# A change to a kernel

A Trainium2 kernel in raw Bass. Each change is traced through the code before it is run; then its result is given, and at the end why.

## The inputs

From the reference program:

~~~python
D_MODEL = 2048
BATCH = 1
SEQ = 256
DEPTH = 4
N_MIXERS = 4
N_SSD = (DEPTH + 3) // 4
N_FOX = (DEPTH + 2) // 4
N_MLA = (DEPTH + 1) // 4
N_S5 = DEPTH // 4
ALPHA = (2.0 * DEPTH) ** 0.25
BETA = (8.0 * DEPTH) ** -0.25
LN_EPS = 1e-5
RMS_EPS = 1e-6
Q_BLOCK = 128
SSD_EXPAND = 2
SSD_D_INNER = SSD_EXPAND * D_MODEL
SSD_HEADDIM = 64
SSD_HEADS = SSD_D_INNER // SSD_HEADDIM
SSD_GROUPS = 8
SSD_STATE = 128
SSD_CONV = 4
SSD_CHUNK = 128
SSD_CONV_DIM = SSD_D_INNER + 2 * SSD_GROUPS * SSD_STATE
SSD_IN_DIM = SSD_D_INNER + SSD_CONV_DIM + SSD_HEADS
DT_PROJ_SCALE = 0.1
FOX_HEADS = 16
FOX_HEAD_DIM = D_MODEL // FOX_HEADS
FOX_WIDTH = FOX_HEADS * FOX_HEAD_DIM
FOX_IN_DIM = 4 * FOX_WIDTH + FOX_HEADS
FGATE_PROJ_SCALE = 0.1
MLA_HEADS = 16
MLA_Q_RANK = 512
MLA_KV_RANK = 512
MLA_NOPE = 128
MLA_ROPE = 64
MLA_V = 128
MLA_WIDTH = MLA_HEADS * MLA_V
MLA_IN_DIM = MLA_Q_RANK + MLA_KV_RANK + MLA_ROPE + MLA_WIDTH
ROPE_BASE = 10000.0
S5_WIDTH = D_MODEL
S5_GROUP = 16
def setup_inputs(seed=0):
    out = dict(first_inputs(seed))
    for name, value in second_inputs(seed + 1).items():
        if name != "x":
            out[name + "_2"] = value
    return out
def setup_inputs(seed=0):
    import zlib
    import numpy as np
    out = dict(_drawn_inputs(seed))
    spreads = {}
    factors = {'ssd_conv_b': 5.59,
     'ssd_norm_w': 8.0,
     'mla_q_norm': 8.0,
     'mla_kv_norm': 8.0,
     's5_lambda_re': 64.0,
     's5_lambda_im': 64.0,
     's5_log_step': 64.0,
     's5_b_re': 64.0,
     's5_b_im': 64.0,
     's5_c_re': 64.0,
     's5_c_im': 64.0,
     's5_d': 6.666,
     's5_w_glu': 2.892,
     's5_b_glu': 8.0,
     'g_mix_2': 3.149,
     'diff_lambda_2': 4.531,
     'diff_subln_2': 5.566,
     'g_cross_2': 8.0,
     'g_mem_2': 8.0,
     'g_ffn_2': 4.094,
     'conv_b_2': 28.654,
     'g_final_2': 7.703}
    for name, (base, spread) in spreads.items():
        noise = np.random.default_rng([zlib.crc32(name.encode()), seed]).standard_normal(out[name].shape)
        drawn = base * np.exp(spread * noise) if base else spread * noise
        out[name] = jnp.asarray(drawn.astype(out[name].dtype))
    for name, factor in factors.items():
        out[name] = (out[name] * factor).astype(out[name].dtype)
    return out
~~~

## The kernel

This version passes the check below. Parts that the changes do not touch are left out, as marked.

~~~python
from contextlib import ExitStack
import numpy as np
import concourse.bass as bass
from concourse import mybir
F32 = mybir.dt.float32
F32R = mybir.dt.float32r
I32 = mybir.dt.int32
ACT = mybir.ActivationFunctionType
ALU = mybir.AluOpType
AX = mybir.AxisListType
P = 128
T = 256
# ... lines 13 to 153 left out
C_ID, C_TRI, C_TRIQ, C_ONES = 0, 128, 256, 384
# ... lines 155 to 160 left out
def shape_constants():
# ... lines 162 to 181 left out
    add = np.zeros((16, 512), np.float32)
    add[:10] = np.where(dist >= 0, 0, NEG)
    count = (dist >= 0) * ((dist <= 128) * 1 + (dist % 4 == 0) * 1 + (dist % 16 == 0) * 1)
    add[10:] = np.where(count > 0, np.log(np.maximum(count, 1)), NEG)
# ... lines 186 to 191 left out
    con, hot, add = shape_constants()
# ... lines 193 to 224 left out
class At:
    def __init__(self, first, step=0, it=None):
        self.first, self.step, self.it = first, step, it
# ... lines 228 to 234 left out
    def value(self):
        return self.first if self.it is None else self.it * self.step + self.first
def wait(engine, sem, at, k=0):
    at = at.plus(k) if isinstance(at, At) else At(at + k)
    if at.it is not None:
# ... lines 240 to 243 left out
class Claims:
    def __init__(self):
        self.used, self.local, self.step, self.it = [0, 0], [0, 0], (0, 0), None
    def loop(self, it, step, start=1):
        self.it, self.step, self.local, self.start = it, step, [0, 0], start
# ... lines 249 to 252 left out
    def claim(self, pair):
        if self.it is None:
# ... lines 255 to 261 left out
def program(nc, a, keep):
# ... lines 263 to 292 left out
    ident = con[:, C_ID:C_ID + P]
# ... lines 294 to 414 left out
    banks = keep.enter_context(nc.psum_tensor("banks", [P, 8, N], F32))
    bank = [banks[:, i, :] for i in range(8)]
# ... lines 417 to 424 left out
    slots_used = sem("slots_used")
# ... lines 426 to 433 left out
    xl_ready = sem("xl_ready")
# ... lines 435 to 562 left out
    def slot_width(n):
        i = n.first + n.step * (n.it is not None)
# ... lines 565 to 571 left out
    def split_high(act, n, early=False):
        if n.it is None and (n.first >= SLOTS or (n.first in EARLY and not early)):
# ... lines 574 to 578 left out
    def split_low(dve, n, early=False):
        if n.it is None and (n.first >= SLOTS or (n.first in EARLY and not early)):
# ... lines 581 to 596 left out
    def products(pe, n, chunks, width, pair, first, last, xh=XH, xl=XL, k0=0, cols=None, done=True, only=None,
                 tts=range(TT)):
# ... lines 599 to 636 left out
    def last_products(pe, claims, slot, i, source, chunks=4, begun=(0, 0, 0, 0)):
        for tt in range(TT):
            for c in range(4):
# ... lines 640 to 643 left out
                if tt == 1 and c == 2 and i is not None:
                    turn_groups(pe, i, source, 0, 2)
        if i is not None:
# ... lines 647 to 658 left out
    def first_products(pe, claims, n, width, pair, i, source):
        wait(pe, free[pair], claims.claim(pair))
        for s in range(2):
            pe.wait_ge(xl_ready, 8 * i + s + 1)
            products(pe, n.plus(s), 4, width, pair, s == 0, False, k0=4 * s, tts=(0,), done=False)
        turn_groups(pe, i, source, 4, 6)
        for s in range(2):
            pe.wait_ge(xl_ready, 8 * i + 4 + s + 1)
            products(pe, n.plus(s), 4, width, pair, s == 0, False, k0=4 * s, tts=(1,))
            turn_groups(pe, i, source, 6 + s, 7 + s)
        pe.wait_ge(xl_ready, 8 * i + 7)
        products(pe, n.plus(2), 4, width, pair, False, False, k0=8)
        pe.wait_ge(xl_ready, 8 * i + 8)
        products(pe, n.plus(3), 4, width, pair, False, True, k0=12)
    def add_half(dve, slot, tt, c):
        if tt == 0:
            half_count[0] += 1
            dve.wait_ge(half_done, half_count[0])
        else:
            dve.wait_ge(slots_used, slot + c + 1)
        at = acc[:, tt, c * N:c * N + N]
        ins = nc.vector.tensor_tensor(at, at, bank[c][:, :], ALU.add)
        if c % 2:
            ins.then_inc(free[c // 2], 1)
        dve.drain()
        nc.vector.bn_stats(stats[:, tt, c, :], at)
    half_count = [0]
    def add_out(dve, n, c, pair):
        wait(dve, slots_used, n, c + 1)
        for tt in range(TT):
            at = acc[:, tt, c * N:c * N + N]
            ins = nc.vector.tensor_tensor(at, at, pairs[pair][tt][:, :], ALU.add)
        ins.then_inc(free[pair], 1)
    def evacuate(act, dst, pair, n, width=N):
        wait(act, slots_used, n, 1)
        for tt in range(TT):
            ins = nc.scalar.activation(dst[:, tt, 0:width], pairs[pair][tt][:, 0:width], ACT.Copy)
        ins.then_inc(free[pair], 1)
    asked = {"act": 0, "pe": 0, "pow": 0}
    served_pe, served_act, served_pool = [0], [0], [0]
    def ask(kind):
        asked[kind] += 1
        return asked[kind]
    def narrow_products(pe, n, out):
        wait(pe, lo_ready, n, 1)
        place = n.first % PARTS
        wh = WH[:, place, :].rearrange("p (k n) -> p k n", k=KC)
        wl = WL[:, place, :].rearrange("p (k n) -> p k n", k=KC)
        for k in range(KC):
            nc.tensor.matmul(out, wh[:, k, :], XH[:, k, :], start=k == 0, stop=False)
# ... lines 709 to 714 stand in the diff
            if i == 0:
                pe.wait_ge(x_loaded[tt], 16)
                pe.wait_ge(ident_loaded, 16)
            else:
                pe.wait_ge(src_ready, 4 * turn_after[i] + 2 * tt + c // 8 + 1)
            wait(pe, xl_ready, 8 * i + q - 3)
            for k in range(4):
                ins = nc.tensor.transpose(bank[4 + q % 4][:, k * P:k * P + P],
                                          source[:, tt, (c + k) * P:(c + k + 1) * P], ident)
            ins.then_inc(xt_done, 1)
    def turn_high(act, i, lo=0, hi=8):
        for q in range(lo, hi):
            tt, c = q // 4, 4 * (q % 4)
            if i == 5:
                act.wait_ge(slots_used, CKV_SLOT + 2 * (q % 4) + 2)
            act.wait_ge(xt_done, 8 * i + q + 1)
            nc.scalar.activation(XH[:, c:c + 4, tt * P:tt * P + P],
                                 bank[4 + q % 4][:, :].rearrange("p (k t) -> p k t", k=4), ACT.Copy).then_inc(xh_ready, 1)
    def turn_low(dve, i, lo=0, hi=8):
        for q in range(lo, hi):
            tt, c = q // 4, 4 * (q % 4)
            dve.wait_ge(xh_ready, 8 * i + q + 1)
            at = (slice(None), slice(c, c + 4), slice(tt * P, tt * P + P))
            nc.vector.tensor_tensor(XL[at], bank[4 + q % 4][:, :].rearrange("p (k t) -> p k t", k=4),
                                    XH[at].bitcast(F32), ALU.subtract).then_inc(xl_ready, 1)
    def scale_residual(dve):
        for tt in range(TT):
            nc.vector.tensor_scalar(acc[:, tt, :], acc[:, tt, :], ALPHA, None, ALU.mult)
        dve.drain()
    turn_after = {0: 0, 1: 0, 2: 1, 3: 2, 4: 3, 5: 5, 6: 6, 7: 7}
    HALVES = [(tt, slice(h * D // 2, (h + 1) * D // 2)) for tt in range(TT) for h in range(2)]
    def statistics(dve, source, c):
        dve.drain()
        for tt in range(TT):
            nc.vector.bn_stats(stats[:, tt, c, :], source[:, tt, c * N:c * N + N])
    def last_out(dve, slot, i, norm, begun=False):
        if not begun:
            split_low(dve, At(slot + LEAD))
        for c in range(4):
            add_half(dve, slot, 0, c)
        norm(dve, 0)
        for c in range(3):
            add_half(dve, slot, 1, c)
        if i is not None:
            turn_low(dve, i, 0, 2)
        add_half(dve, slot, 1, 3)
        norm(dve, 1)
        if i is not None:
# ... lines 763 to 768 left out
    def last_splits(act, slot, i, begun=False):
# ... lines 770 to 772 left out
        if i is not None:
            turn_high(act, i, 0, 2)
        split_high(act, At(slot + 2 + LEAD))
        if i is not None:
            turn_high(act, i, 2, 4)
        split_high(act, At(slot + 3 + LEAD))
        if i is not None:
# ... lines 780 to 796 left out
            dve.wait_ge(pow_done, ask("pow"))
            for at in halves:
                nc.vector.scalar_tensor_tensor(acc[:, tt, at], acc[:, tt, at], powout[:, tt:tt + 1], offs[:, at],
                                               ALU.mult, ALU.add).then_inc(src_ready, 1)
        return norm
    def rms_norm(r, source, target):
        def norm(dve, tt, of=stats):
            aggregate(dve, tt, of)
            one = slice(tt, tt + 1)
            nc.vector.tensor_tensor(powin[:, one], mv[:, tt, 0:1], mv[:, tt, 0:1], ALU.mult)
            dve.drain()
            nc.vector.scalar_tensor_tensor(powin[:, one], powin[:, one], RMS_EPS, mv[:, tt, 1:2], ALU.add,
                                           ALU.add).then_inc(pow_asked, 1)
            dve.wait_ge(norm_loaded, norm_count[r])
            dve.wait_ge(pow_done, ask("pow"))
            for t, at in HALVES:
                if t == tt:
                    nc.vector.scalar_tensor_tensor(target[:, tt, at], source[:, tt, at], powout[:, one], gain[:, at],
                                                   ALU.mult, ALU.mult).then_inc(src_ready, 1)
        return norm
    def power(pool, count, lo=0, hi=TT):
        wait(pool, pow_asked, count)
        nc.gpsimd.tensor_tensor(powout[:, lo:hi], powin[:, lo:hi], con[:, C_NHALF:C_NHALF + hi - lo],
                                ALU.pow).then_inc(pow_done, 1)
    def norm_powers(pool, slot=None, r=None):
        for tt in range(TT):
            served_pool[0] += 1
            power(pool, served_pool[0], tt, tt + 1)
            if tt == 0 and slot is not None:
                first_lows(pool, slot, r)
    LAYER_NORMS = (1, 2, 3, 5)
    norm_count = {}
    loads = 0
    for r in range(1, 10):
        loads += 32 if r in LAYER_NORMS else 16
        norm_count[r] = loads
    def load_norm(pool, r):
        if r > 1:
            pool.wait_ge(src_ready, 4 * (r - 1))
        pool.dma_start(gain[:, :], a["gains"][r - 1, :].partition_broadcast(P)).then_inc(norm_loaded, 16)
        if r in LAYER_NORMS:
            pool.dma_start(offs[:, :], a["ln_b"][LAYER_NORMS.index(r), :].partition_broadcast(P)).then_inc(norm_loaded, 16)
    def ssd_tensor(pe, claims):
        def turn_rows():
            pe.wait_ge(dt_rows, 1)
            for i, rows in enumerate((dtT, acsT, eaT)):
                for c in range(TT):
                    at = (i * TT + c) * 64
                    ins = nc.tensor.transpose(bank[6][:, at:at + 64], rows[:, c * P:c * P + P], ident[0:64, 0:64])
            ins.then_inc(dt_turned, 1)
        def turn_out(g):
            wait(pe, normed, g, 1)
            for k in range(4):
                for tt in range(TT):
                    ins = nc.tensor.transpose(bank[6 + k // 2][:, (k % 2) * T + tt * P:(k % 2) * T + tt * P + P],
                                              yn[:, tt, k * P:k * P + P], ident)
            ins.then_inc(yt_done, 1)
        def diagonal(g, c):
            wait(pe, m_ready, g.times(4), 2 * c + 2)
            wait(pe, xdt_ready, g, 1)
            if c == 1:
                wait(pe, state_ready, g, 1)
            for e in range(E8):
                ins = nc.tensor.matmul(bank[4 + c][:, e * 64:e * 64 + 64], em[:, c, e, :],
                                       xdt[:, c, e * 64:e * 64 + 64], start=True, stop=True)
            ins.then_inc(ydiag_done, 1)
        def group(g, n, first, last):
            if not first:
                turn_out(g.plus(-1))
            wait(pe, free[1], claims.claim(1))
            for s in range(4):
                products(pe, n.plus(s), 4, N, 1, s == 0, s == 3, k0=4 * s)
            if first:
                turn_rows()
            wait(pe, free[0], claims.claim(0))
            products(pe, n.plus(4), 4, N, 0, True, False)
            wait(pe, nat_ready, g.times(2), 1)
            wait(pe, y_read, g.times(3))
            if first:
                pe.wait_ge(dt_ready, 1)
            else:
                wait(pe, yl_ready, g)
            for k in range(6):
                for tt in range(TT):
                    source = natx[:, tt, k * P:k * P + P] if k < 4 else natbc[:, tt, (k - 4) * P:(k - 3) * P]
                    ins = nc.tensor.transpose(bank[4 + k // 2][:, (k % 2) * T + tt * P:(k % 2) * T + tt * P + P],
                                              source, ident)
            ins.then_inc(turned, 1)
            for s in range(1, 4):
                products(pe, n.plus(4 + s), 4, N, 0, False, s == 3, k0=4 * s)
            wait(pe, x_silu, g, 1)
            for tt in range(TT):
                for k in range(4):
                    nc.tensor.transpose(bank[4 + tt][:, k * P:k * P + P], xc[:, k, tt * P:tt * P + P], ident)
            nc.tensor.transpose(bank[6][:, 0:P], xc[:, 4, 0:P], ident).then_inc(back_done, 1)
            for c in range(TT):
                ins = nc.tensor.matmul(bank[7][:, c * P:c * P + P], xc[:, 4, c * P:c * P + P],
                                       xc[:, 5, c * P:c * P + P], start=True, stop=True)
            ins.then_inc(cb_done, 1)
            o = n.plus(8)
            if first:
                wait(pe, free[1], claims.claim(1))
            for c in range(3):
                if first:
                    products(pe, o.plus(c), 4, 256, 1, c == 0, False, k0=4 * c)
                else:
                    out_products_of(pe, claims, o, c, 1 - c % 2)
            diagonal(g, 0)
            wait(pe, bnat_ready, g, 1)
            nc.tensor.matmul(bank[5][:, :], bnat[:, :], xdte[:, :], start=True, stop=True).then_inc(state_done, 1)
            if first:
                products(pe, o.plus(3), 4, 256, 1, False, True, k0=12)
            else:
                out_products_of(pe, claims, o, 3, 0)
            diagonal(g, 1)
            wait(pe, y_read, g.times(3), 1)
            nc.tensor.matmul(bank[4][:, :], xc[:, 5, P:T], state[:, :], start=True, stop=True).then_inc(yoff_done, 1)
            if not first and not last:
                wait(pe, free[0], claims.claim(0))
                for s in range(4):
                    products(pe, n.plus(12 + s), 4, 256, 0, s == 0, s == 3, k0=4 * s)
        first_products(pe, claims, At(0), 256, 0, 0, acc)
        narrow_products(pe, At(4), bank[7][:, 0:T])
        group(At(0), At(5), True, False)
        with pe.Fori(1, SSD_GROUPS - 1) as it:
            claims.loop(it, (4, 3))
# ... lines 923 to 929 stand in the diff
        def time_steps_one():
            act.wait_ge(dt_asked, 1)
            nc.scalar.activation(t2, t2, ACT.Exp, scale=-1.0)
            nc.scalar.activation(hcol[:, 1:2], hcol[:, 1:2], ACT.Exp)
            act.drain()
            nc.scalar.activation(t3, t2, ACT.Ln, bias=1.0).then_inc(dt_exp, 1)
        def time_steps_two():
            act.wait_ge(dt_asked, 2)
            nc.scalar.activation(eaT[:, 0:P], acsT[:, 0:P], ACT.Exp, scale=-1.0, bias=acsT[:, P - 1:P])
            nc.scalar.activation(eaT[:, P:T], acsT[:, P:T], ACT.Exp)
            act.drain().then_inc(dt_rows, 1)
        def high_out(g):
            wait(act, yt_done, g, 1)
            for k in range(4):
                ins = nc.scalar.activation(YH[:, k, :], bank[6 + k // 2][:, (k % 2) * T:(k % 2) * T + T], ACT.Copy,
                                           scale=nwg(g, k))
            ins.then_inc(yh_ready, 1)
        def exps(g, k):
            wait(act, seg_ready, g.times(4), k + 1)
            nc.scalar.activation(decay[:, k % 2, :, :], decay[:, k % 2, :, :], ACT.Exp).then_inc(decay_ready, 1)
        def group(g, n, first, last):
            if not first:
                high_out(g.plus(-1))
            for s in range(4):
                split_high(act, n.plus(s + LEAD))
            wait(act, gated, g)
            evacuate(act, natx, 1, n.plus(3))
            act.drain().then_inc(nat_ready, 1)
            for s in range(4, 6):
                split_high(act, n.plus(s + LEAD))
            wait(act, conv_ready, g, 1)
            wait(act, ydiag_done, g.times(2))
            nc.scalar.activation(em[:, :, :, :].rearrange("p c e t -> p (c e t)")[:, 0:6 * T],
                                 xc[:, :, :].rearrange("p k t -> p (k t)"), ACT.Tanh, scale=0.5).then_inc(tanh_ready, 1)
            split_high(act, n.plus(6 + LEAD))
            wait(act, back_done, g, 1)
            wait(act, state_done, g)
            nc.scalar.activation(bnat[:, :], bank[6][:, 0:P], ACT.Copy).then_inc(bnat_ready, 1)
            split_high(act, n.plus(7 + LEAD))
            wait(act, normed, g)
            evacuate(act, natz, 0, n.plus(7))
            exps(g, 0)
            split_high(act, n.plus(8 + LEAD))
            act.drain()
            nc.scalar.activation(tz[:, :, :], natz[:, :, :], ACT.Tanh, scale=0.5).then_inc(nat_ready, 1)
            exps(g, 1)
            split_high(act, n.plus(9 + LEAD))
            exps(g, 2)
# ... lines 978 to 1009 left out
    def nwg(g, k):
        if g.it is None:
            return nw[:, 4 * g.first + k:4 * g.first + k + 1]
        return nw[:, bass.ds(g.it * 4 + (4 * g.first + k), 1)]
    def ssd_vector(dve):
# ... lines 1015 to 1048 left out
        def heads(x, g, lo=0, n=E8):
            if g.it is None:
# ... lines 1051 to 1078 left out
        def group(g, n, first, last):
            if not first:
                low_out(g.plus(-1))
            if g.it is None:
# ... lines 1083 to 1196 left out
    def load_decay_rows(pool, g):
        if g.it is None:
# ... lines 1199 to 1221 left out
    def pick(at):
        return slice(at.first, at.first + 1) if at.it is None else bass.ds(at.value(), 1)
    def turn_qk(pe, m, p, kind):
# ... lines 1225 to 1229 left out
        for j, at in enumerate((0, K_AT[kind])):
            for tt in range(TT):
                ins = nc.tensor.transpose(bank[4][:, j * T + tt * P:j * T + tt * P + P],
                                          nat[:, p, tt, at:at + P], ident)
        if kind == "mla":
            for tt in range(TT):
                ins = nc.tensor.transpose(bank[6][0:64, tt * P:tt * P + P], qpe[:, tt, :], ident)
# ... lines 1237 to 1251 left out
    def turn_probs(pe, m, kind):
# ... lines 1253 to 1257 left out
        for j in range(3):
            ins = nc.tensor.transpose(bank[6][:, j * P:j * P + P], prob[:, j * P:j * P + P], ident)
# ... lines 1260 to 1267 left out
    def turn_head(pe, m):
        wait(pe, head_ready, m, 1)
        for tt in range(TT):
            ins = nc.tensor.transpose(bank[7][:, T + tt * P:T + tt * P + P], yh[:, tt, :], ident)
# ... lines 1272 to 1302 left out
    def logits(dve, m, kind):
# ... lines 1304 to 1313 left out
        else:
            added = toep[:, pick(m.plus(-MIX_HEAD)), :].rearrange("p h t -> p (h t)")
            if kind == "diff" and m.it is None:
# ... lines 1317 to 1335 left out
        dve.drain()
        for q, lo, keys in ((0, 0, P), (1, P, T)):
            nc.vector.tensor_scalar(prob2[:, lo:lo + keys], prob2[:, lo:lo + keys], rsum[:, 1, q:q + 1], None, ALU.mult)
        dve.drain()
        for q, lo, keys in ((0, 0, P), (1, P, T)):
            ins = nc.vector.scalar_tensor_tensor(prob[:, lo:lo + keys], prob[:, lo:lo + keys], rsum[:, 0, q:q + 1],
                                                 prob2[:, lo:lo + keys], ALU.mult, ALU.subtract)
        ins.then_inc(mixed_ready, 1)
    def probs_to_sbuf(dve, m, kind):
        dve.drain()
        wait(dve, pv_done, m)
        wait(dve, probT_done, m, 1)
        if kind != "diff":
            nc.vector.reciprocal(rsum[:, 0, :], psum_[:, 0, :])
        nc.vector.tensor_copy(probT[:, 0:384], bank[6][:, 0:384]).then_inc(probT_ready, 1)
    def head_output(dve, m, p, kind, place):
        if kind == "fox":
            nc.vector.scalar_tensor_tensor(zz[:, :, :], tzh[:, p, :, :], 1.0, nat[:, p, :, 384:512], ALU.add, ALU.mult)
        dve.drain()
        wait(dve, headT_done, m)
        wait(dve, pv_done, m, 1)
        for tt in range(TT):
            at = bank[7][:, tt * P:tt * P + P]
            if kind == "diff":
                ins = nc.vector.tensor_copy(yh[:, tt, :], at)
            elif kind == "flat":
                ins = nc.vector.tensor_scalar(yh[:, tt, :], at, rsum[:, 0, tt:tt + 1], None, ALU.mult)
            else:
                gate = zz[:, tt, :] if kind == "fox" else z4[:, tt, place * P:place * P + P]
                ins = nc.vector.scalar_tensor_tensor(yh[:, tt, :], at, rsum[:, 0, tt:tt + 1], gate, ALU.mult, ALU.mult)
        if kind != "diff":
            ins.then_inc(head_ready, 1)
            return
        dve.drain()
        nc.vector.tensor_tensor(zz[:, :, :], yh[:, :, :], yh[:, :, :], ALU.mult)
        dve.drain()
        nc.vector.tensor_reduce(ay[:, :], zz[:, :, :], axis=AX.X, op=ALU.add)
        dve.drain()
        nc.vector.tensor_scalar(powin[:, 0:TT], ay[:, :], 1.0 / P, RMS_EPS, ALU.mult, ALU.add).then_inc(pow_asked, 1)
        wait(dve, pow_done, m, 1 - MIX_HEAD + POWERS_BEFORE_MIX)
        for tt in range(TT):
            ins = nc.vector.tensor_scalar(yh[:, tt, :], yh[:, tt, :], powout[:, tt:tt + 1], None, ALU.mult)
        ins.then_inc(head_ready, 1)
    def head_low(dve, m, place, kind):
        wait(dve, headh_ready, m, 1)
        nc.vector.scalar_tensor_tensor(YL[:, place, :], bank[7][:, T:2 * T],
                                       subg[:, 0:1] if kind == "diff" else HEAD_SCALE[kind],
# ... lines 1383 to 1388 stand in the diff
                                    ident[0:16, 0:16])
            for h in range(2):
                ins = nc.tensor.matmul(bank[6][:, h * T:h * T + T], ident[0:16, h:h + 1].to_broadcast([16, P]), cumT[:, :],
                                       start=True, stop=True)
            ins.then_inc(cum_done, 1)
        def body(m, n, first):
            o = 0
            for h in range(4):
                pair, p = h % 2, h % 2
                before, two = not (first and h == 0), not (first and h < 2)
                if first and h == 0:
                    first_products(pe, claims, n, N, pair, 1, acc)
                else:
                    wait(pe, free[pair], claims.claim(pair))
                for s in range(4):
                    if not (first and h == 0):
                        products(pe, n.plus(4 * h + s + o), 4, N, pair, s == 0, s == 3, k0=4 * s)
                    if s == 0 and two:
                        turn_head(pe, m.plus(h - 2))
                    if s == 0 and before:
                        turn_qk(pe, m.plus(h - 1), 1 - p, "fox")
                    if s == 1 and before:
                        scores(pe, m.plus(h - 1), "fox")
                    if s == 2 and before:
                        turn_probs(pe, m.plus(h - 1), "fox")
                    if s == 3 and before:
                        values(pe, m.plus(h - 1), 1 - p, "fox")
                    if s == 0 and first and h == 1:
                        turn_gates()
                if h == 0 and first:
                    narrow_products(pe, n.plus(4), bank[7][:, 0:T])
                    o = 1
                if h == 1 and not first:
                    o = 4
                    wait(pe, headl_ready, m)
                    for c in range(4):
                        out_products_of(pe, claims, n.plus(8), c, c % 2)
        body(At(0), At(FOX_SLOT), True)
        with pe.Fori(1, 4) as it:
            claims.loop(it, (4, 4))
            body(At(0, 4, it), At(FOX_SLOT - 3, 20, it), False)
            claims.end(3)
        last_heads_tensor(pe, claims, FOX_HEADS - 1, "fox", MLA_SLOT - 4, 2, acc)
    def last_heads_tensor(pe, claims, m, kind, slot, i, source, chunks=4, begun=None):
        begun = begun or [0, 0, 0, 0]
        def begin(c, upto):
            begin_half(pe, claims, slot, chunks, begun, c, upto)
# ... lines 1436 to 1566 left out
    def mla_tensor(pe, claims):
# ... lines 1568 to 1576 left out
        for tt in range(TT):
            ins = nc.tensor.transpose(bank[4][:, tt * 64:tt * 64 + 64], kpeT[:, tt * P:tt * P + P], ident[0:64, 0:64])
# ... lines 1579 to 1582 left out
        for j in range(2):
            for tt in range(TT):
                for k in range(4):
                    ins = nc.tensor.transpose(bank[4 + 2 * j + tt][:, k * P:k * P + P],
                                              lat[:, j, tt, k * P:k * P + P], ident)
# ... lines 1588 to 1591 left out
        for tt in range(TT):
            ins = nc.tensor.transpose(bank[4][0:64, tt * P:tt * P + P], kper[:, tt, :], ident)
# ... lines 1594 to 1915 left out
    TURN4, R4 = 0, 1
    CHUNKS5 = 16
    BLOCK5 = [((i // 4) % 2, i % 4) for i in range(35)] + [(1, 0), (1, 1), (1, 2), (0, 3), (1, 3)]
    TWO_PI_SAFE = 6.283185
    def s5_tensor(pe, claims):
        def across(i, ks=range(4)):
            pair, s = BLOCK5[i]
            if s == 0 and ks[0] == 0:
                wait(pe, free[pair], claims.claim(pair))
            if i >= 32 and ks[0] == 0:
                pe.wait_ge(y5l_ready, s + 1)
            products_across(pe, At(S5_SLOT + i), pair, s, ks)
        def turn_inputs(c):
            pe.wait_ge(bs_ready, c + 1)
            if c:
                pe.wait_ge(direct_copied, c)
            for x in range(2):
                for j in range(4):
                    ins = nc.tensor.transpose(bank[4 + 2 * x][:, j * P:j * P + P],
                                              bs5[:, x, j, :, :].rearrange("p s i -> p (s i)"), ident)
            ins.then_inc(bsT_done, 1)
        def inputs_of(c):
            pe.wait_ge(wb_ready, c + 1)
            pe.wait_ge(u4_ready, c // 4 + 1 if c else 1)
            if c:
                pe.wait_ge(v_read, c)
            for x in range(2):
                for j in range(4):
                    ins = nc.tensor.matmul(bank[5][:, x * T + j * 64:x * T + j * 64 + 64], wb5[:, x, j, :],
                                           uy5[:, c + 1, j * 64:j * 64 + 64], start=True, stop=True)
            ins.then_inc(v_done, 1)
        def direct_of(c):
            pe.wait_ge(csel_ready, c + 1)
            for j in range(4):
                for x in range(2):
                    ins = nc.tensor.matmul(bank[4][0:32, j * P:j * P + P], bs5[:, x, j, 0, :],
                                           cs5[:, x, j, 0:4, :].rearrange("p n i -> p (n i)"),
                                           start=x == 0, stop=x == 1)
            ins.then_inc(direct_done, 1)
        def outputs_of(c):
            pe.wait_ge(state_made, c + 1)
            pe.wait_ge(direct_ready, c + 1)
            if c:
                pe.wait_ge(y5_read, c)
            for j in range(4):
                out = bank[7][:, j * 64:j * 64 + 64]
                for x in range(2):
                    nc.tensor.matmul(out, cs5[:, x, j, 1:5, :].rearrange("p n i -> p (n i)"), x5[:, x, j, :],
# ... lines 1964 to 1969 stand in the diff
            across(i)
            if i < 2:
                turn_groups(pe, 3, acc, 6 + i, 7 + i)
        turn_inputs(0)
        for c in range(CHUNKS5):
            i = 4 + 2 * c
            if c == 0:
                across(i)
            inputs_of(c)
            direct_of(c)
            if c:
                across(i)
            across(i + 1, (0, 1))
            outputs_of(c)
            across(i + 1, (2,))
            if c + 1 < CHUNKS5:
                turn_inputs(c + 1)
            across(i + 1, (3,))
        for i in range(36, 40):
            across(i)
        def outs(j, i, swap=0):
            pe.wait_ge(o5l_ready, j + 1)
            for c in range(4):
                out_products_of(pe, claims, At(S5_SLOT + i), c, (c + swap) % 2)
        def gate(j, i, pair):
            wait(pe, free[pair], claims.claim(pair))
            for s in range(4):
                products_across(pe, At(S5_SLOT + i + s), pair, s)
        outs(0, 40)
        gate(2, 44, 0)
        outs(1, 48, 1)
        gate(3, 52, 1)
        outs(2, 56)
# ... lines 2003 to 2008 stand in the diff
    def s5_scalar(act):
        n = S5_SLOT
        def trig(c):
            act.wait_ge(part_ready, c + 1)
            if c:
                act.wait_ge(state_made, c)
            nc.scalar.activation(trig5[:, 1, :], turns5[:, 1, :], ACT.Sin, scale=-TWO_PI_SAFE)
            nc.scalar.activation(trig5[:, 0, :], turns5[:, 1, :], ACT.Abs)
            act.drain()
            nc.scalar.activation(trig5[:, 0, :], trig5[:, 0, :], ACT.Sin, scale=-TWO_PI_SAFE,
                                 bias=halfpi[:, 0:1]).then_inc(trig_ready, 1)
        def stack(b, cols, parts):
            lo, hi = cols
            view = banks[:, 2 * (b % 2):2 * (b % 2) + 2, :].rearrange("p b (c k s) -> p (b c) k s", c=2, s=4)
            for i in parts:
                j, t = i // 4, i % 4
                ins = nc.scalar.activation(uy5[32 * (3 - t):32 * (3 - t) + 32, 1 + 4 * b + lo:1 + 4 * b + hi, j * 64:j * 64 + 64],
                                           view[32 * j:32 * j + 32, lo:hi, :, t], ACT.Copy)
            return ins
        def turned_inputs(c):
            act.wait_ge(bsT_done, c + 1)
            for x in range(2):
                ins = nc.scalar.activation(wb5[:, x, :, :].rearrange("p j i -> p (j i)"), bank[4 + 2 * x][:, :], ACT.Copy)
            ins.then_inc(wb_ready, 1)
        def direct(c):
            act.wait_ge(direct_done, c + 1)
            view = bank[4][0:32, :].rearrange("p (j w) -> p j w", j=4)
            for q in range(4):
                at = slice(32 * q, 32 * q + 32)
                ins = nc.scalar.activation(dt5[at, :, 32 * (3 - q):P], view[:, :, 0:32 * (q + 1)], ACT.Copy)
            ins.then_inc(direct_copied, 1)
        def unstack(c, parts):
            act.wait_ge(y5_done, c + 1)
            view = uy5[:, c, :].rearrange("p (k s) -> p k s", s=4)
            for i in parts:
                j, t = i // 4, i % 4
                ins = nc.scalar.activation(view[32 * j:32 * j + 32, :, t],
                                           bank[7][32 * t:32 * t + 32, j * 64:j * 64 + 64], ACT.Copy)
            return ins
        def gelus(q):
            at = uy5[:, 4 * q:4 * q + 4, :]
            nc.scalar.activation(at, at, ACT.Gelu_apprx_tanh)
        def highs(q):
            nc.scalar.activation(XH[:, 4 * q:4 * q + 4, :], uy5[:, 4 * q:4 * q + 4, :], ACT.Copy).then_inc(y5h_ready, 1)
        def keep_z(b):
            act.wait_ge(slots_used, n + 16 + 4 * b + 4)
            pair = b % 2
            nc.scalar.activation(z5[:, 4 * b:4 * b + 4, :].rearrange("p c t -> p (c t)"),
# ... lines 2057 to 2140 left out
    def s5_vector(dve):
# ... lines 2142 to 2223 left out
        for q in range(4):
            at = slice(32 * q, 32 * q + 32)
            nc.vector.tensor_copy(jump5[at, 32 * (3 - q):32 * (3 - q) + 32], ident[at, 32 * q:32 * q + 32])
# ... lines 2227 to 2385 left out
    def memory_tensor(pe, claims):
        for j in range(2):
            wait(pe, free[j], claims.claim(j))
        for s in range(4):
            pe.wait_ge(xl_ready, 36 + s + 1)
# ... lines 2391 to 2397 left out
        for h in range(MEM_HEADS):
            for tt in range(TT):
                ins = nc.tensor.transpose(bank[2 + h // 2][:, (h % 2) * T + tt * P:(h % 2) * T + tt * P + P],
                                          knat[:, tt, h * P:h * P + P], ident)
# ... lines 2402 to 2512 left out
                head_to_sbuf(act, m.plus(h), h, h, n.plus(4 * h + 3), kind)
            if not first:
                for c in range(4):
                    split_high(act, n.plus(8 + c + LEAD))
        body(At(MIX_HEAD), At(MIX_SLOT), "diff", "diff", True)
        with act.Fori(1, 3) as it:
            body(At(MIX_HEAD, 2, it), At(MIX_SLOT - 4, 12, it), "diff", "diff", False)
        body(At(MIX_HEAD + 6), At(MIX_SLOT + 32), "flat", "diff", False)
        with act.Fori(4, 8) as it:
            body(At(MIX_HEAD, 2, it), At(MIX_SLOT - 4, 12, it), "flat", "flat", False)
        last_heads_scalar(act, CROSS_HEAD - 1, "flat", CROSS_SLOT - 4, 6, 2)
    def mix_vector(dve):
        def body(m, n, kind, before, first):
            for h in range(2):
                was = kind if h else before
                one = not (first and h == 0)
                for s in range(4):
                    if s == 0 and one:
                        qk_to_sbuf(dve, m.plus(h - 1), was)
                    split_low(dve, n.plus(4 * h + s + LEAD))
                    if s == 0 and one:
                        logits(dve, m.plus(h - 1), was)
                    if s == 1 and not first:
                        head_low(dve, m.plus(h - 2), h, before)
                    if s == 2 and one:
                        if was == "diff":
                            mix_maps(dve, m.plus(h - 1))
                        probs_to_sbuf(dve, m.plus(h - 1), was)
                    if s == 3 and one:
                        head_output(dve, m.plus(h - 1), 1 - h, was, None)
            if not first:
                for c in range(4):
                    split_low(dve, n.plus(8 + c + LEAD))
                    add_out(dve, n.plus(8), c, c % 2)
        body(At(MIX_HEAD), At(MIX_SLOT), "diff", "diff", True)
        with dve.Fori(1, 3) as it:
            body(At(MIX_HEAD, 2, it), At(MIX_SLOT - 4, 12, it), "diff", "diff", False)
        body(At(MIX_HEAD + 6), At(MIX_SLOT + 32), "flat", "diff", False)
        with dve.Fori(4, 8) as it:
            body(At(MIX_HEAD, 2, it), At(MIX_SLOT - 4, 12, it), "flat", "flat", False)
        asked["pow"] += 6
        last_heads_vector(dve, CROSS_HEAD - 1, "flat", CROSS_SLOT - 4, 6, rms_norm(7, acc, src), 2)
    def mix_pool(pool):
        with pool.Fori(1, 7) as it:
            power(pool, At(POWERS_BEFORE_MIX, 1, it))
        served_pool[0] += 6
    CROSS_BANKS = (6, 7, 4, 5)
    HEADS = range(MEM_HEADS)
# ... lines 2561 to 2566 stand in the diff
                ins = nc.tensor.transpose(bank[4 + h // 2][:, (h % 2) * T + tt * P:(h % 2) * T + tt * P + P],
                                          nat[:, 0, tt, h * P:h * P + P], ident)
        ins.then_inc(cqT_done, 1)
        qT = nat[:, 1, :, :].rearrange("p t (h n) -> p (t h) n", n=T)
        pe.wait_ge(cqT_ready, 1)
        for h in HEADS:
            for tt in range(TT):
                ins = nc.tensor.matmul(bank[CROSS_BANKS[h]][:, tt * T:tt * T + T], qT[:, h, tt * P:tt * P + P],
                                       memk[:, h, :], start=True, stop=True)
            ins.then_inc(cs_done, 1)
        for h in HEADS:
            pe.wait_ge(cprob_ready, h + 1)
            for kc in range(TT):
                for tt in range(TT):
                    ins = nc.tensor.transpose(bank[CROSS_BANKS[h]][:, kc * T + tt * P:kc * T + tt * P + P],
                                              cprob[:, h, tt, kc * P:kc * P + P], ident)
            ins.then_inc(cpT_done, 1)
        wait(pe, free[1], claims.claim(1))
        for h in HEADS:
            pe.wait_ge(cpT_ready, h + 1)
            for tt in range(TT):
                for kc in range(TT):
                    ins = nc.tensor.matmul(pairs[1][tt][:, h * P:h * P + P],
# ... lines 2590 to 2601 stand in the diff
        for s in range(4):
            split_high(act, At(CROSS_SLOT + s + LEAD))
        evacuate(act, nat[:, 0, :, :], 0, At(CROSS_SLOT + 3))
        act.drain().then_inc(cq_nat, 1)
        for h in HEADS:
            act.wait_ge(cmax_ready, h + 1)
            for tt in range(TT):
                ins = nc.scalar.activation(cprob[:, h, tt, :], bank[CROSS_BANKS[h]][:, tt * T:tt * T + T], ACT.Exp,
                                           scale=SCALE["flat"], bias=cmax[:, h, tt:tt + 1],
                                           accum_out=csum[:, h, tt:tt + 1])
            act.drain().then_inc(cprob_ready, 1)
        act.wait_ge(coT_done, 1)
        for b in range(2):
            nc.scalar.activation(YH[:, 2 * b:2 * b + 2, :].rearrange("p h t -> p (h t)"), bank[4 + b][:, :], ACT.Copy)
        act.drain().then_inc(coh_ready, 1)
        last_splits(act, CROSS_SLOT + 4, 7)
    def cross_vector(dve):
        for s in range(4):
            split_low(dve, At(CROSS_SLOT + s + LEAD))
        dve.wait_ge(cqT_done, 1)
        qT = nat[:, 1, :, :].rearrange("p t (h n) -> p (t h n)", n=T)
        for b in range(2):
            ins = nc.vector.tensor_copy(qT[:, b * N:b * N + N], bank[4 + b][:, :])
        dve.drain().then_inc(cqT_ready, 1)
        for h in HEADS:
            dve.wait_ge(cs_done, h + 1)
            nc.vector.tensor_reduce(cmax[:, h, :], bank[CROSS_BANKS[h]][:, :].rearrange("p (t k) -> p t k", t=TT),
                                    axis=AX.X, op=ALU.max, negate=True)
            dve.drain()
            nc.vector.tensor_scalar(cmax[:, h, :], cmax[:, h, :], SCALE["flat"], None, ALU.mult).then_inc(cmax_ready, 1)
        for h in HEADS:
            dve.wait_ge(cpT_done, h + 1)
            nc.vector.tensor_copy(cprobT[:, h, :], bank[CROSS_BANKS[h]][:, :]).then_inc(cpT_ready, 1)
        nc.vector.reciprocal(csum[:, :, :], csum[:, :, :])
        dve.drain()
        dve.wait_ge(cpv_done, 1)
        for tt in range(TT):
            ins = nc.vector.tensor_tensor(nat[:, 0, tt, :].rearrange("p (h n) -> p h n", n=P),
                                          pairs[1][tt][:, :].rearrange("p (h n) -> p h n", n=P),
                                          csum[:, :, tt:tt + 1].to_broadcast([P, MEM_HEADS, P]), ALU.mult)
        ins.then_inc(free[1], 1)
        dve.drain().then_inc(co_nat, 1)
        dve.wait_ge(coh_ready, 1)
        for b in range(2):
            nc.vector.tensor_tensor(YL[:, 2 * b:2 * b + 2, :].rearrange("p h t -> p (h t)"), bank[4 + b][:, :],
                                    YH[:, 2 * b:2 * b + 2, :].bitcast(F32).rearrange("p h t -> p (h t)"), ALU.subtract)
        dve.drain().then_inc(col_ready, 1)
        last_out(dve, CROSS_SLOT + 4, 7, rms_norm(8, acc, src))
    FF_BLOCKS = DFF // N
    def ffn_tensor(pe, claims):
        def turn_block(source, b):
            for k in range(4):
                for tt in range(TT):
                    ins = nc.tensor.transpose(bank[b + k // 2][:, (k % 2) * T + tt * P:(k % 2) * T + tt * P + P],
                                              source[:, tt, k * P:k * P + P], ident)
# ... lines 2657 to 2724 left out
    def ffn_vector(dve):
# ... lines 2726 to 2736 left out
        def body(i, n, first):
            dve.drain()
            at = i.times(4)
            at = slice(0, 4) if at.it is None else bass.ds(at.value(), 4)
# ... lines 2741 to 2782 left out
    def _(sp):
# ... lines 2784 to 2805 left out
    def _(pool):
        pool.dma_start(ident, a["con"][:, C_ID:C_ID + P]).then_inc(ident_loaded, 16)
# ... lines 2808 to 2853 left out
    def _(act):
# ... lines 2855 to 2872 left out
    def _(dve):
# ... lines 2874 to 2895 left out
    def _(pe):
# ... lines 2897 to 2918 left out
~~~

## The check

Each version is built for the chip and then run in the instruction-level simulator with its race detector on. The run must end, and the outputs must be finite and agree with the reference within bounds. A version can fail by a data race, a semaphore race, a deadlock, NaN or inf, wrong values, a read of memory that it has not written, or a refusal by the build. The simulator fills memory that was never written with NaN and refuses most reads of bytes that still belong to an earlier tile.

## Change 1, to the kernel above

~~~diff
--- before.py
+++ after.py
@@ -709,6 +709,9 @@
             nc.tensor.matmul(out, wl[:, k, :], XH[:, k, :], start=False, stop=False)
             ins = nc.tensor.matmul(out, wh[:, k, :], XL[:, k, :], start=False, stop=k == KC - 1)
         ins.then_inc(slots_used, 1)
+    def keep_busy(pe, out, count):
+        for _ in range(count):
+            nc.tensor.transpose(out, ident, ident)
     def turn_groups(pe, i, source, lo, hi):
         for q in range(lo, hi):
             tt, c = q // 4, 4 * (q % 4)
@@ -923,7 +926,9 @@
             group(At(0, 1, it), At(1, 16, it), False, False)
             claims.end(SSD_GROUPS - 2)
         group(At(SSD_GROUPS - 1), At(1 + 16 * (SSD_GROUPS - 1)), False, True)
+        keep_busy(pe, bank[6][:, 0:P], 60)
         turn_out(At(SSD_GROUPS - 1))
+        keep_busy(pe, bank[5][:, 0:P], 24)
         wait(pe, yl_ready, SSD_GROUPS)
         last_products(pe, claims, FOX_SLOT - 4, 1, acc)
     def ssd_scalar(act):
@@ -1383,6 +1388,7 @@
                                        YH[:, place, :].bitcast(F32), ALU.mult, ALU.subtract).then_inc(headl_ready, 1)
     def fox_tensor(pe, claims):
         def turn_gates():
+            keep_busy(pe, bank[5][:, 0:P], 32)
             pe.wait_ge(gate_rows, 1)
             for tt in range(TT):
                 nc.tensor.transpose(bank[7][:, T + tt * 16:T + tt * 16 + 16], cumT[:, tt * P:tt * P + P],
@@ -1964,6 +1970,8 @@
                                      start=x == 0, stop=False)
                 ins = nc.tensor.matmul(out, dt5[:, j, :], uy5[:, c + 1, j * 64:j * 64 + 64], start=False, stop=True)
             ins.then_inc(y5_done, 1)
+        pe.wait_ge(xl_ready, 25)
+        keep_busy(pe, bank[4][:, 0:P], 60)
         turn_groups(pe, 3, acc, 4, 6)
         for i in range(4):
             pe.wait_ge(xl_ready, 28 + i + 1)
@@ -2003,6 +2011,7 @@
         pe.wait_ge(o5l_ready, 4)
         for c in range(3):
             out_products_of(pe, claims, At(CKV_SLOT - 4), c, c % 2)
+        keep_busy(pe, bank[4][:, 0:P], 30)
         turn_groups(pe, 4, src, 0, 4)
         out_products_of(pe, claims, At(CKV_SLOT - 4), 3, 1)
         turn_groups(pe, 4, src, 4, 8)
@@ -2561,6 +2570,7 @@
     def cross_tensor(pe, claims):
         first_products(pe, claims, At(CROSS_SLOT), N, 0, 6, src)
         pe.wait_ge(kT_ready, 1)
+        keep_busy(pe, bank[7][:, 0:P], 14)
         pe.wait_ge(cq_nat, 1)
         for h in HEADS:
             for tt in range(TT):
@@ -2590,12 +2600,14 @@
                                            cprobT[:, h, kc * T + tt * P:kc * T + tt * P + P],
                                            memv[:, kc, h * P:h * P + P], start=kc == 0, stop=kc == 1)
         ins.then_inc(cpv_done, 1)
+        keep_busy(pe, bank[6][:, 0:P], 8)
         pe.wait_ge(co_nat, 1)
         for h in HEADS:
             for tt in range(TT):
                 ins = nc.tensor.transpose(bank[4 + h // 2][:, (h % 2) * T + tt * P:(h % 2) * T + tt * P + P],
                                           nat[:, 0, tt, h * P:h * P + P], ident)
         ins.then_inc(coT_done, 1)
+        keep_busy(pe, bank[6][:, 0:P], 16)
         pe.wait_ge(col_ready, 1)
         last_products(pe, claims, CROSS_SLOT + 4, 7, src)
     def cross_scalar(act):
~~~

### Trace

1. Hunks in order.
- `keep_busy(pe, out, count)`: `count` transposes of `ident` into `out`, with no semaphore.
- SSD tail: 60 into `bank[6][:, 0:P]` before `turn_out(At(7))`, 24 into bank 5 after it.
- FoX `turn_gates`: 32 into bank 5, before the `gate_rows` wait.
- S5 start: new `pe.wait_ge(xl_ready, 25)`, then 60 into bank 4.
- S5 end: 30 into bank 4 before `turn_groups(pe, 4, src, 0, 4)`.
- Cross: 14 into bank 7 after `kT_ready`; 8 into bank 6 after `cpv_done`; 16 into bank 6 after `coT_done`.

2. Is the operand form legal? The out slice is [128, 128] fp32, 512 bytes inside one 2 KiB bank. `turn_groups` issues the same shape, `bank[...][:, k * P:k * P + P]` with `ident` as third operand. The new data operand is `ident` itself, a 128 by 128 SBUF slice of `con`. Its load is awaited by PE at i = 0: `pe.wait_ge(ident_loaded, 16)`, ahead of every new call. Each call stands after an `ins.then_inc` has been issued, so no increment moves to another instruction.

3. SSD, bank 6, g = 7. Which engine could still read it? `turn_out(6)` filled banks 6 and 7 for `high_out` and the low half; PE then waits `yl_ready` >= 7 before the `turned` transposes. Those fill bank 6 with k = 4, 5; the next PE write, `bank[6][:, 0:P]` from `xc[:, 4, 0:P]`, follows `x_silu` >= 8. Its printed reader is ACT: `nc.scalar.activation(bnat[:, :], bank[6][:, 0:P], ACT.Copy).then_inc(bnat_ready, 1)`. PE waits `bnat_ready` >= 8 before the state matmul, earlier in program order than the new burst. The vector body of this group is left out; on the printed lines bank 6 is idle.

4. SSD, bank 5. `diagonal(7, 1)` writes it last, and the vector engine consumes it to make `yn`. `turn_out(7)` begins with `wait(pe, normed, g, 1)`, value 8, and the normalised output depends on that read. The 24 transposes follow that wait. Banks 6 and 7, read meanwhile for YH and YL, are different banks.

5. FoX, h = 1, s = 0. `turn_qk` has just written bank 4, which another engine may be reading; the burst goes to bank 5. Last printed bank 5 use: `turn_groups` i = 1, q = 5, released by `xl_ready` 14. `first_products` ends with `pe.wait_ge(xl_ready, 8 * i + 8)`, which is 16. `scores` comes only at s = 1, so no scores have been issued yet.

6. S5 start, bank 4. Previous writer: turn 3, q = 0, whose subtract raises `xl_ready` to 8*3+0+1 = 25. The new wait asks exactly 25. The following q = 4 waits 8*3+4-3 = 25 as well. Can the new wait hang? Its increment needs only q = 0, issued earlier in the preceding last products; q = 4 already needed the same value. `xl_ready` rises in DVE order through `turn_low`, so 25 is not met by a later group.

7. S5 end, bank 4. Last writer is `direct_of(15)`; ACT copies it into `dt5`. `outputs_of(15)` waits `direct_ready` >= 16 and multiplies `dt5[:, j, :]`, so those copies are complete. Blocks 36 to 39, `outs` and `gate` use the pairs, banks 0 to 3 on the printed views. The burst comes after all of them, and turn 4's q = 0 rewrites bank 4 on the same queue.

8. Cross, bank 7. `first_products` with i = 6 turned q = 7 into bank 7 and then waited `xl_ready` >= 56, q = 7's own value. Score matmuls into bank 7 come later on PE. Nothing else is printed in between.

9. Cross, bank 6, both bursts. `CROSS_BANKS[0]` is 6: probabilities transposed there are copied by DVE with `cpT_ready` at h = 0, and PE waits up to 4 before the value matmuls. After that DVE reads pairs[1], and ACT and DVE read banks 4 and 5. Bank 6 is next written by turn 7, q = 2, also on PE.

10. Could a burst clear an accumulation's bits? The Trainium skill's PSUM page says `first_mm` clears the whole bank's bits over the written quadrants. At each call the open or pending sums lie in other banks; banks 4 to 7 hold only finished groups there.

11. No fault emerges. The riskiest access is the 60 transposes into bank 6 ahead of the `normed` wait; `wait(pe, bnat_ready, g, 1)` closes it. Hidden vector lines leave a small doubt. The forecast is a pass with unchanged values.

Verdict before the run: it passes the check (chance of passing: 91 in 100).

### Result

The version passed the check. It also gave the right result on a Trainium2 chip.

## Why change 1 passed

A near version failed with a data race:

~~~text
PsumBankConflict: PSUM bank conflict (core 0): PE WRITE(banks) and the earlier DVE READ(banks) both use PSUM bank 7, partitions 0-31, and nothing orders them: the earlier instruction is DVE instruction #806 and engine PE is only synchronized with DVE instructions through #803.
Prior Instruction I-3792 : DVE TensorScalarPtr wait:S[slots_used]>=134 out=[dt.float32@f1_set:[[256, 16], [1, 256]]] in=[dt.float32@banks_set+3584:[[4096, 16], [1, 256]], dt.float32@fcol_set:[[1, 16], [1, 1]]] op0=AluOpType.add reverse0=False op1=AluOpType.bypass reverse1=False apply_transpose=False is_tensor_scalar_addr=False is_scalar_tensor_tensor=False is_tensor_tensor_scan=False negate_second_output=False 
[cut]
~~~

From that version to this one:

~~~diff
--- before.py
+++ after.py
@@ -849,6 +849,4 @@
             ins.then_inc(dt_turned, 1)
         def turn_out(g):
-            if g.it is None:
-                keep_busy(pe, bank[6][:, 0:P], 60 if g.first else 40)
             wait(pe, normed, g, 1)
             for k in range(4):
@@ -929,4 +927,5 @@
             claims.end(SSD_GROUPS - 2)
         group(At(SSD_GROUPS - 1), At(1 + 16 * (SSD_GROUPS - 1)), False, True)
+        keep_busy(pe, bank[6][:, 0:P], 60)
         turn_out(At(SSD_GROUPS - 1))
         keep_busy(pe, bank[5][:, 0:P], 24)
@@ -1390,5 +1389,5 @@
     def fox_tensor(pe, claims):
         def turn_gates():
-            keep_busy(pe, bank[7][:, T:T + P], 32)
+            keep_busy(pe, bank[5][:, 0:P], 32)
             pe.wait_ge(gate_rows, 1)
             for tt in range(TT):
~~~

The easiest place to break is `turn_gates`, because its burst is issued before `pe.wait_ge(gate_rows, 1)`. At the end of h = 0, `narrow_products(pe, n.plus(4), bank[7][:, 0:T])` left the gate sums in bank 7, and at the burst nothing yet orders PE behind DVE's read of them.

The near version sent the 32 transposes to `bank[7][:, T:T + P]`. The columns differ from those sums, but the bank is the same. The message names the DVE `TensorScalarPtr` that waits `slots_used`>=134 and reads 16 partitions by 256 columns at bank 7. PE is ordered with DVE only through #803, and the reader is #806. The same-bank transposes after `gate_rows` are likely protected by that wait, whose increment is on a left-out line.

This version writes `bank[5][:, 0:P]`. The last printed user of bank 5 is `turn_groups` with i = 1, q = 5. Its ACT read precedes its DVE subtract, which raises `xl_ready` to 14. `first_products` ends with `pe.wait_ge(xl_ready, 8 * i + 8)`, which is 16, ahead of the burst.

The deciding rule is the PSUM page's: guard PSUM by bank and quadrant, not by address. The message applies it to bank 7, partitions 0-31.

The trace in hindsight. The forecast was right. Step 5 decided it: bank 5, `xl_ready` 14 against a wait for 16, both recounted. 

Step 11 put the greatest risk at bank 6 before `normed`, while the near version's conflict lay in `turn_gates`; step 5 never mentions the pending gate sums in bank 7.

Step 7 rests on a left-out line: the printed ACT copy raises `direct_copied`, and who raises `direct_ready` is not shown. Steps 3 and 4 rest on the hidden vector body of the group, and step 6 on hidden parts of the last products. The pass settles these doubts for the simulator's checks; the chip result shows only that the output was right there.

To carry over. When filler PE writes are added before a wait, check every pending reader of the whole target PSUM bank, not only of the columns written, and find an earlier wait that already covers that reader.
